# A change to a kernel

A Trainium2 kernel in raw Bass. Each change is traced through the code before it is run; then its result is given, and at the end why.

## The inputs

From the reference program:

~~~python
D_MODEL = 1024
BATCH = 1
SEQ = 256
DEPTH = 2
CTX_LEN = 256
GRID_W = 64
N_MIXERS = 4
ALPHA = (2 * DEPTH) ** 0.25
BETA = (8 * DEPTH) ** -0.25
LN_EPS = 1e-5
ATT_HEADS = 8
ATT_HEAD_DIM = D_MODEL // (2 * ATT_HEADS)
ROPE_THETA = 10000.0
Q_BLOCK = 128
POOL_WINDOWS = (2, 4, 8, 16)
POOL_GROUP = D_MODEL // len(POOL_WINDOWS)
FFT_GROUPS = 4
FFT_GROUP = D_MODEL // FFT_GROUPS
HY_BANDS = 16
HY_EMB = 2 * HY_BANDS + 1
HY_FILTER_HIDDEN = 64
HY_TARGET = 1e-2
HY_FAST = 0.3
HY_SLOW = 1.5
N_EXPERTS = 16
N_GROUPS = 4
EXPERTS_PER_GROUP = N_EXPERTS // N_GROUPS
TOP_K = 2
D_EXPERT = 1024
MOE_BLOCK = 256
kernel_name = "hybrid_diffusion_interleaved_moe_trunk"
_drawn_inputs = setup_inputs
def setup_inputs(seed: int = 0) -> dict:
    key = jax.random.key(seed)
    ks = list(jax.random.split(key, 40))
    f32 = jnp.float32
    def nrm(i, shape, s):
        return jax.random.normal(ks[i], shape, f32) * s
    nA, nB, nC, nD = n_layers_of(0), n_layers_of(1), n_layers_of(2), n_layers_of(3)
    D = D_MODEL
    return {
        "x": nrm(0, (BATCH, SEQ, D), 1.0),
        "c": nrm(1, (BATCH, D), 1.0),
        "ctx": nrm(2, (BATCH, CTX_LEN, D), 1.0),
        "c_ctx": nrm(3, (D,), 1.0),
        "mod_w": nrm(4, (DEPTH, D, 6 * D), 0.3 * D ** -0.5),
        "mod_b": nrm(5, (DEPTH, 6 * D), 0.02),
        "ln_g": 1.0 + nrm(6, (DEPTH, 2, D), 0.02),
        "ln_b": nrm(7, (DEPTH, 2, D), 0.02),
        "attn_wqkv": nrm(8, (nA, D, 3 * D), D ** -0.5),
        "attn_wo": nrm(9, (nA, D, D), BETA * D ** -0.5),
        "attn_lam": nrm(10, (nA, 4, ATT_HEAD_DIM), 0.1),
        "attn_subln": 1.0 + nrm(11, (nA, 2 * ATT_HEAD_DIM), 0.02),
        "pool_w": nrm(12, (nB, len(POOL_WINDOWS), POOL_GROUP, POOL_GROUP), BETA * POOL_GROUP ** -0.5),
        "pool_scale": 1.0 + nrm(13, (nB, D), 0.02),
        "fnet_w": nrm(14, (nC, D, D), BETA * D ** -0.5),
        "fnet_b": nrm(15, (nC, D), 0.02),
        "hy_win": nrm(16, (nD, D, 3 * D), D ** -0.5),
        "hy_bin": nrm(17, (nD, 3 * D), 0.02),
        "hy_conv_w": nrm(18, (nD, 3, 3 * D), 3 ** -0.5),
        "hy_conv_b": nrm(19, (nD, 3 * D), 0.02),
        "hy_f1": nrm(20, (nD, HY_EMB, HY_FILTER_HIDDEN), HY_EMB ** -0.5),
        "hy_fb1": nrm(21, (nD, HY_FILTER_HIDDEN), 0.02),
        "hy_f2": nrm(22, (nD, HY_FILTER_HIDDEN, HY_FILTER_HIDDEN), HY_FILTER_HIDDEN ** -0.5),
        "hy_fb2": nrm(23, (nD, HY_FILTER_HIDDEN), 0.02),
        "hy_f3": nrm(24, (nD, HY_FILTER_HIDDEN, 2 * D), 0.02),
        "hy_freq": 1.0 + nrm(25, (nD, HY_FILTER_HIDDEN), 0.02),
        "hy_skip": nrm(26, (nD, D), 0.1),
        "hy_wo": nrm(27, (nD, D, D), BETA * D ** -0.5),
        "hy_bo": nrm(28, (nD, D), 0.02),
        "router_w": nrm(29, (D, N_EXPERTS), D ** -0.5),
        "router_b": nrm(30, (N_EXPERTS,), 0.01),
        "moe_wg": nrm(31, (DEPTH, N_EXPERTS, D, D_EXPERT), D ** -0.5),
        "moe_wu": nrm(32, (DEPTH, N_EXPERTS, D, D_EXPERT), D ** -0.5),
        "moe_wd": nrm(33, (DEPTH, N_EXPERTS, D_EXPERT, D), BETA * D_EXPERT ** -0.5),
    }
def setup_inputs(seed=0):
    import zlib
    import numpy as np
    out = dict(_drawn_inputs(seed))
    spreads = {}
    factors = {}
    for name, (base, spread) in spreads.items():
        noise = np.random.default_rng([zlib.crc32(name.encode()), seed]).standard_normal(out[name].shape)
        drawn = base * np.exp(spread * noise) if base else spread * noise
        out[name] = __import__('jax').numpy.asarray(drawn.astype(out[name].dtype))
    for name, factor in factors.items():
        out[name] = (out[name] * factor).astype(out[name].dtype)
    return out
~~~

## The kernel

This version passes the check below. Parts that the changes do not touch are left out, as marked.

~~~python
import math
from contextlib import ExitStack
import concourse.bass as bass
from concourse import mybir
F32 = mybir.dt.float32
I32 = mybir.dt.int32
ALU = mybir.AluOpType
ACT = mybir.ActivationFunctionType
AX = mybir.AxisListType.X
P = 128
D = 1024
KT = D // P
TOK = 256
TT = TOK // P
NB = 512
HALF = D // 2
HEADS, HD = 8, 64
HPJ = 4
KEYS = 2 * TOK
KEYT = KEYS // P
NE, NG, EG = 16, 4, 4
SLOTS = 64
DEPTH = 2
ALPHA = (2 * DEPTH) ** 0.25
EPS = 1e-5
LAM_INIT = 0.8 - 0.6 * math.exp(-0.3 * 0)
SCALE = HD ** -0.5
NMOD = 6 * D // NB
SH1, SC1, G1, SH2, SC2, G2 = range(6)
RING = 10
SHIFT = 2
UNIT = 4096
EU = 6
BAND = P + 8
PHASE_A = ([("mod", m) for m in range(4)]
           + [(k, j) for j in range(2) for k in ("q", "k", "v")] + [("wo", 0), ("wo", 1)])
A_POS = {u: n for n, u in enumerate(PHASE_A)}
NA = len(PHASE_A)
SUMS = [(0, m) for m in range(4, NMOD)] + [(1, m) for m in range(NMOD)]
SUMS0 = NMOD - 4
NSUM = len(SUMS)
BC = [(0, m) for m in range(6)]
POOL_UNIT = NE * EU
LAYER_BASE = [0, POOL_UNIT + 1]
PAIRS = NE // 2
GROUPS = [(kind, j, t) for j in range(2) for kind, n in (("q", 2), ("k", 4), ("v", 4)) for t in range(n)]
EVAC, _n = [], {"dve": 0, "act": 0}
for _kind, _j, _t in GROUPS:
    _e = "dve" if _kind == "q" or (_kind == "k" and _t < TT) else "act"
    EVAC.append((_e, _n[_e]))
    _n[_e] += 1
QK = [g for g, (kind, _, _) in enumerate(GROUPS) if kind != "v"]
QK_N = {g: n for n, g in enumerate(QK)}
STEPS = [(j, t, h) for j in range(2) for t in range(TT) for h in range(HPJ)]
NS = len(STEPS)
FILL = {s: [] for s in range(NS + 3)}
# ... lines 57 to 60 left out
JOBS = ("lncols", "g1_0", "cols", "g1_1", "gt_0", "joint_0", "joint_1", "gt_1", "rbias")
JOB_AT = {10: (0,), 11: (1,), 12: (2, 3), 13: (4,), 14: (5,), 15: (6,), 16: (7, 8)}
JOB_BANK = (6, 6, 7, 6, 6, 7, 6, 2, 3)
C_ID, C_TRI, C_ONE, C_IOTA, C_SELL, C_SELC = (P * i for i in range(6))
C_ROW = 6 * P
C_PLUS = C_ROW + 2 * NMOD - 1
C_LT = C_PLUS + 1
C_SUM = C_LT + EG * EG
C_EPS = C_SUM + NE
C_FLAT = C_EPS + 1
C_END = C_FLAT + 1
def constants():
# ... lines 73 to 96 left out
    rope = np.ascontiguousarray(rope.reshape(TT, P, 2 * HD).transpose(1, 0, 2).reshape(P, -1))
    band = np.zeros((TOK, 4, TOK), np.float32)
    for g, win in enumerate((2, 4, 8, 16)):
        for s in range(TOK):
            lo, hi = max(s - win // 2, 0), min(s - win // 2 + win, TOK)
            band[lo:hi, g, s] = 1.0 / (hi - lo)
            band[s, g, s] -= 1.0
    c[:, C_FLAT] = np.round(band.sum(0, dtype=np.float64), 6)[0, 0]
    near = np.stack([band[0:P, :, 0:BAND], band[P:TOK, :, TOK - BAND:TOK]], 1)
    return {"consts": c, "rope": rope, "band": np.ascontiguousarray(near.reshape(P, -1))}
def trunk(nc, x, c, ctx, c_ctx, mod_w, mod_b, ln_g, ln_b, attn_wqkv, attn_wo, attn_lam, attn_subln,
          pool_w, pool_scale, router_w, router_b, moe_wg, moe_wu, moe_wd, consts, rope, band, out):
    with ExitStack() as st:
        def sb(name, n, dt=F32, p=P):
            return st.enter_context(nc.sbuf_tensor(name, [p, n], dt))
        sems = {}
        def sem(name):
            if name not in sems:
                sems[name] = st.enter_context(nc.semaphore(name))
            return sems[name]
        ring = sb("ring", RING * UNIT)
        xn = sb("xn", TT * D)
        tra = sb("tra", 2 * D)
# ... lines 120 to 132 left out
        ps = st.enter_context(nc.psum_tensor("ps", [P, 8, NB], F32))
# ... lines 134 to 145 left out
        def one(a, k, s=0):
            return a[:, s, k % 4, k // 4:k // 4 + 1]
        def xone(b, n, k):
            return xcol[:, b, n, k % 4, k // 4:k // 4 + 1]
        def slot(s):
            return ring[:, s * UNIT:(s + 1) * UNIT]
        hT = ring[:, 4 * UNIT:5 * UNIT].rearrange("p (k t) -> p k t", k=KT)
        kT = ring[:, 5 * UNIT:6 * UNIT].rearrange("p (h t) -> p h t", h=HEADS)
        vv = ring[:, 6 * UNIT:7 * UNIT].rearrange("p (t n) -> p t n", t=KEYT)
        hnat = ring[:, 6 * UNIT:7 * UNIT].rearrange("p (t n) -> p t n", t=KEYT)
        e8, e9 = 8 * UNIT, 9 * UNIT
        qT = [a.rearrange("p (h t) -> p h t", h=HPJ) for a in (ring[:, 7 * UNIT:7 * UNIT + 1024], ring[:, e9:e9 + D])]
        osb = ring[:, 7 * UNIT + 2048:8 * UNIT].rearrange("p (t n) -> p t n", t=TT)
        cin = ring[:, 7 * UNIT + 2048:8 * UNIT].rearrange("p (t n) -> p t n", t=TT)
        modc = ring[:, e8:e8 + 2 * D]
        mod = ring[:, e8 + 2 * D:e8 + 4 * D]
        nat = [ring[:, e8 + i * NB:e8 + i * NB + NB] for i in range(2)]
        rtmp = [ring[:, e8 + i * NB:e8 + i * NB + NB] for i in (2, 3)]
        gate1 = ring[:, e9 + D:e9 + 2 * D]
        small9 = ring[:, e9 + 2 * D:e9 + 3 * D]
        ybuf = ring[:, e9 + 3 * D:e9 + 4 * D]
        zbuf = [ring[:, e9:e9 + D], small9]
        pr = [work[:, b * 2 * NB:(b + 1) * 2 * NB].rearrange("p (n k) -> p n k", n=2) for b in range(2)]
        att = [tra[:, b * NB:(b + 1) * NB] for b in range(2)]
        aT = [tra[:, (2 + b) * NB:(3 + b) * NB] for b in range(2)]
        oT = [a.rearrange("p (k t) -> p k t", k=KT) for a in (ring[:, e8:e8 + D], tra[:, 0:D])]
        ropes = small9[:, 0:256].rearrange("p (t c n) -> p t c n", t=TT, c=2)
        lamb = small9[:, 256:512]
# ... lines 174 to 199 left out
        pair_b = pair[:, TT * NG * EG * EG:]
        prob = small[:, 0:32].rearrange("p (t e) -> p t e", t=TT)
        sel = small[:, 32:64].rearrange("p (t e) -> p t e", t=TT)
        wgt = small[:, 64:96].rearrange("p (t e) -> p t e", t=TT)
        rt = small[:, 128:160].rearrange("p (t e) -> p t e", t=TT)
        gs = small[:, 160:168].rearrange("p (t g) -> p t g", t=TT)
        gt2 = small[:, 168:176].rearrange("p (t g) -> p t g", t=TT)
        col = small[:, 176:186]
        def ring_slot(v):
            return (v + SHIFT) % RING, v // RING + 1
        def landed(eng, v):
            s, n = ring_slot(v)
            eng.wait_ge(sem(f"ring_loaded_{s}"), 16 * n)
        def used(eng, v):
            eng.wait_ge(sem("unit_used"), NA + v + 1)
        def early_used(eng, unit):
            eng.wait_ge(sem("unit_used"), A_POS[unit] + 1)
        def score_bank(s):
            return 0 if s in (10, 12, 14) else 2
        def group_done(eng, g):
            kind, j, t = GROUPS[g]
            if t == (1 if kind == "q" else 3):
                early_used(eng, (kind, j))
            else:
                eng.wait_ge(sem("qkv_done"), sum(1 for k2, _, t2 in GROUPS[:g + 1] if t2 != (1 if k2 == "q" else 3)))
        def mixed(eng, t, h):
            if t == 0:
                eng.wait_ge(sem("mix_done"), 2)
            else:
                early_used(eng, ("wo", h))
# ... lines 230 to 232 left out
            else:
                if h is None:
                    eng.wait_ge(sem("norm_act"), 3 * n + 3)
                eng.wait_ge(sem("norm_dve"), n + 1)
        def in_order(n, to, src):
            if n == 1:
                return to, src
            return to.rearrange("p (k f) -> p f k", k=4), src.rearrange("p (f k) -> p f k", k=4)
        def first_unit(layer, e):
            return LAYER_BASE[layer] + e * EU
        def further(eng, layer, chunk, body, first=None, end=None):
            eng.wait_ge(sem("routed"), layer + 1)
            chunks = eng.value_load(nchunk[0:1, 0:1], min_val=0, max_val=TOK // SLOTS - 1)
            with eng.If(chunks > 0):
                if first is not None:
                    first()
                with eng.Fori(0, chunks) as ci:
                    if chunk is not None:
                        chunk(ci)
                    with eng.Fori(0, NE) as e:
                        body(ci * NE + e, e)
                if end is not None:
                    end()
        def columns(w, n):
            return w[:, n * NB:(n + 1) * NB].rearrange("(k p) n -> p k n", p=P)
        def early_slot(u):
            return (u, 1) if u < 4 else (u % 2, 1 + (u - 2) // 2)
        block = st.enter_context(nc.Block())
        @block.sync
        def _(sp):
            def load(dst, src, s):
                sp.dma_start(dst, src).then_inc(s, 16)
            load(crow[0:KT], c.rearrange("a (k p) -> (a k) p", p=P), sem("c_loaded"))
            load(crow[KT:2 * KT], c_ctx.rearrange("(k p) -> k p", p=P), sem("c_loaded"))
            load(cst[:, :], consts, sem("consts_loaded"))
            for u, (kind, i) in enumerate(PHASE_A):
                if u >= 4:
                    sp.wait_ge(sem("unit_used"), u - 3 if u < 6 else u - 1)
                w, n = {"mod": (mod_w[0], i), "q": (attn_wqkv[0], i), "k": (attn_wqkv[0], 2 + i),
                        "v": (attn_wqkv[0], 4 + i), "wo": (attn_wo[0], i)}[kind]
                s, _ = early_slot(u)
                load(slot(s).rearrange("p (k n) -> p k n", k=KT), columns(w, n), sem(f"early_loaded_{s}"))
                if u == 0:
                    load(rows[0][0:NMOD, :], mod_b[0].rearrange("(m n) -> m n", n=NB), sem("rows_loaded_0"))
                if u == 3:
                    load(xn[:, :].rearrange("p (t n) -> p t n", t=TT), x[0].rearrange("(t p) n -> p t n", p=P),
                         sem("x_loaded"))
                    load(cin, ctx[0].rearrange("(t p) n -> p t n", p=P), sem("ctx_loaded"))
            def slot_free(v):
                if v < 2:
                    sp.wait_ge(sem("summed"), NSUM - 1 + v)
                elif v < 6:
                    sp.wait_ge(sem("oT_done"), 2 * TT)
                elif v == 6:
                    sp.wait_ge(sem("mix_done"), 2)
                elif v == 7:
                    normed(sp, 0, 1)
                elif v < RING:
                    sp.wait_ge(sem("unit_used"), NA - RING + v + 1)
                else:
                    used(sp, v - RING)
            def load_expert(layer, e):
                for n in range(EU):
                    v = first_unit(layer, e) + n
                    slot_free(v)
                    s, _ = ring_slot(v)
                    src = (moe_wg, moe_wu, moe_wd)[n // 2][layer, e, (n % 2) * HALF:(n % 2 + 1) * HALF, :]
                    load(slot(s).rearrange("p (k n) -> p k n", k=4), src.rearrange("(p k) n -> p k n", p=P),
                         sem(f"ring_loaded_{s}"))
            def further_loads(layer):
                def body(n, e):
                    used(sp, first_unit(layer, NE) - 1)
                    sp.wait_ge(sem(f"x{layer}_down"), n + 1)
                    for u in range(EU):
                        w = (moe_wg, moe_wu, moe_wd)[u // 2][layer]
                        src = w[bass.ds(e, 1), (u % 2) * HALF:(u % 2 + 1) * HALF, :].rearrange("e (p k) n -> p (e k) n", p=P)
                        load(slot(u).rearrange("p (k n) -> p k n", k=4), src, sem(f"x{layer}_loaded"))
                further(sp, layer, None, body, end=lambda: sp.wait_ge(sem("further_done"), layer + 1))
            for layer in range(DEPTH):
                for e in range(NE):
                    load_expert(layer, e)
                further_loads(layer)
                if layer == 0:
                    slot_free(POOL_UNIT)
                    s, _ = ring_slot(POOL_UNIT)
                    load(slot(s)[:, 0:2048].rearrange("p (k n) -> p k n", k=KT),
                         pool_w[0].rearrange("g (k p) n -> p (g k) n", p=P), sem("pool_loaded"))
                    load(slot(s)[:, 2048:2048 + TT * 4 * BAND], band, sem(f"ring_loaded_{s}"))
            for t in range(TT):
                for h in range(2):
                    sp.wait_ge(sem("out_ready"), 2 * t + h + 1)
                    load(out[0, t * P:(t + 1) * P, h * NB:(h + 1) * NB], xn[:, t * D + h * NB:t * D + (h + 1) * NB],
                         sem("stored"))
            sp.wait_ge(sem("stored"), 16 * 2 * TT)
        @block.gpsimd
        def _(pool):
            for n, (layer, m) in enumerate(SUMS):
                s = 2 + n % 2
                if n < 2:
                    pool.wait_ge(sem("unit_used"), s + 1)
                else:
                    pool.wait_ge(sem("summed"), n - 1)
                pool.dma_start(slot(s).rearrange("p (k n) -> p k n", k=KT), columns(mod_w[layer], m))\
                    .then_inc(sem(f"sum_loaded_{n % 2}"), 16)
            pool.wait_ge(sem("job_out"), 7)
            pool.wait_ge(sem("pool_loaded"), 16)
            pw = slot(ring_slot(POOL_UNIT)[0])[:, 0:2048].rearrange("p (g k n) -> p g k n", g=4, k=2)
            for g in range(4):
                gate = joint[:, g * TOK:(g + 1) * TOK].unsqueeze(1).to_broadcast([P, 2, TOK])
                nc.gpsimd.tensor_tensor(pw[:, g], pw[:, g], gate, ALU.mult).then_inc(sem("pool_gated"), 1)
        @block.tensor
        def _(pe):
            mm = nc.tensor.matmul
            def bank(b, p0=0, p1=P, n0=0, n1=NB):
                return ps[p0:p1, b, n0:n1]
            def turn_blocks(b, src, n=4):
                for k in range(n):
                    last = nc.tensor.transpose(bank(b, 0, P, k * P, k * P + P), src[:, k * P:k * P + P], ident)
                return last
            def early(unit):
                s, n = early_slot(A_POS[unit])
                pe.wait_ge(sem(f"early_loaded_{s}"), 16 * n)
                return slot(s).rearrange("p (k n) -> p k n", k=KT)
            def pick(row, m=P):
                return cst[0:NMOD, C_ID + row:C_ID + row + 1].to_broadcast([NMOD, m])
# ... lines 358 to 363 left out
            for m in range(4 + 1):
                if m < 4:
# ... lines 366 to 368 left out
                    for r in range(2):
                        for g in range(4):
                            k = 4 * r + g
                            last = mm(bank(3 * (m % 2), 32 * g, 32 * g + 32), cs[:, 32 * k:32 * k + 32], w[:, k, :],
                                      start=(r == 0), stop=(r == 1), skip_group_check=True)
                    last.then_inc(sem("unit_used"), 1)
                if m:
                    n = m - 1
# ... lines 377 to 395 left out
            for i in range(KEYT):
                pe.wait_ge(sem("hnat_ready"), i + 1)
                for b in range(2):
                    part = 2 * i + b
                    if part >= 4:
                        pe.wait_ge(sem("hT_copied"), part - 3)
                    turn_blocks(4 + part % 4, hnat[:, i, b * NB:(b + 1) * NB]).then_inc(sem("hT_done"), 1)
            pe.wait_ge(sem("hT_copied"), 2 * KEYT)
            def out_of_psum(g):
                e, n = EVAC[g]
                pe.wait_ge(sem(f"qkv_out_{e}"), n + 1)
            def group(g):
# ... lines 408 to 411 left out
                for k in range(KT):
                    last = mm(bank(g % 2), hT[:, k, t * P:t * P + P], w[:, k, :], start=(k == 0), stop=(k == KT - 1))
                last.then_inc(sem("unit_used" if t == (1 if kind == "q" else 3) else "qkv_done"), 1)
            def turn(g):
                if g in QK_N:
# ... lines 417 to 440 left out
            def turn_probs(s):
                pe.wait_ge(sem("att_ready"), s + 1)
                if s:
                    pe.wait_ge(sem("aT_copied"), s)
                turn_blocks(4, att[s % 2]).then_inc(sem("aT_done"), 1)
# ... lines 446 to 457 left out
            def turn_heads(t):
                pe.wait_ge(sem("o_normed"), t + 1)
                if t == 0:
                    pe.wait_ge(sem("job_out"), 7)
                for b in range(2):
                    turn_blocks((6, 4)[t] + b, osb[:, t, b * NB:(b + 1) * NB]).then_inc(sem("oT_done"), 1)
            def project(t, h):
                wo = early(("wo", h))
                pe.wait_ge(sem("oT_copied"), 2 * (t + 1))
                for k in range(KT):
                    last = mm(bank(2 * t + h), oT[t][:, k, :], wo[:, k, :], start=(k == 0), stop=(k == KT - 1))
                last.then_inc(sem("unit_used" if t else "mix_done"), 1)
            def columns_of(bk, sources):
                c0 = 0
# ... lines 472 to 540 left out
            NT_BANK = (4, 6, 5, 7)
            def keep_clock(bk, n):
                for _ in range(n):
                    mm(bank(bk), ident, cst[:, 0:NB], start=True, stop=True, skip_group_check=True)
            def open_sums(t, k, start):
                to = bank(2 * t + k // 4)
                to = to.rearrange("p (f k) -> p k f", k=4) if start else to.rearrange("p (k f) -> p k f", k=4)
                return mm(to[:, k % 4, :], xT8[:, k, t * P:t * P + P], ident, start=start and k % 4 == 0, stop=True,
                          skip_group_check=True)
            def route(layer):
                n = 2 * layer
                for part in range(2 * TT):
                    t, b = part // 2, part % 2
                    normed(pe, n, t, b)
                    turn_blocks(NT_BANK[part], xn[:, t * D + b * NB:t * D + (b + 1) * NB]).then_inc(sem("nT_done"), 1)
                    if part == 1:
                        keep_clock(NT_BANK[2], 3)
                keep_clock(0, 1)
# ... lines 559 to 573 left out
                    pe.wait_ge(sem("xT8_act"), (KT + 4) * layer + k + 1)
# ... lines 575 to 577 left out
                tri, every = cst[:, C_TRI:C_TRI + P], cst[:, C_ONE:C_ONE + P]
                for lhs, t, c, first, end in ((tri, 0, 0, 1, 1), (every, 0, 1, 1, 0), (tri, 1, 1, 0, 1),
                                              (every, 0, 2, 1, 0), (every, 1, 2, 0, 1)):
                    last = mm(bank(6, 0, P, NE * c, NE * c + NE), lhs, sel[:, t, :], start=bool(first), stop=bool(end),
                              skip_group_check=True)
                last.then_inc(sem("rank_done"), 1)
            def gather(bk, b, slots=P):
                for k in range(4):
                    for t in range(TT):
                        c0 = t * D + b * NB + k * P
                        last = mm(bank(bk, 0, P, k * P, k * P + slots), xn[:, c0:c0 + P], sgat[:, t, 0:slots],
                                  start=(t == 0), stop=(t == TT - 1), skip_group_check=True)
                return last
            def two_halves(b, lhs, w, k0):
                for k in range(4):
                    for h in range(2):
                        last = mm(ps[SLOTS * h:SLOTS * h + SLOTS, b, :], lhs(k0 + k), w[:, k, h * NB:(h + 1) * NB],
                                  start=(k0 + k == 0), stop=(k0 + k == KT - 1), skip_group_check=True)
                return last
            def scatter(sw):
                for t in range(TT):
                    for h in range(2):
                        last = mm(bank(2 * t + h), sw[SLOTS * h:SLOTS * h + SLOTS, t * P:t * P + P],
                                  ysb[SLOTS * h:SLOTS * h + SLOTS, :], start=False, stop=True, skip_group_check=True)
                return last
            def turn_hidden():
                every = hmid.rearrange("p (f k) -> p k f", k=4)
                for k in range(4):
                    last = nc.tensor.transpose(bank(7, 0, P, k * P, k * P + P), every[:, k, :], ident)
                return last
            def turn_weights():
                for t in range(TT):
                    last = nc.tensor.transpose(bank(4, 0, P, t * P, t * P + P), ssc[:, t, :], ident)
                return last
            def slots_in(pb, e2):
                return lambda k: xg[pb][:, k, SLOTS * e2:SLOTS * e2 + SLOTS]
            def h_tile(k):
                return hTt[:, k % 4, SLOTS * (k // 4):SLOTS * (k // 4) + SLOTS]
            def ring_unit(v):
                landed(pe, v)
                return slot(ring_slot(v)[0]).rearrange("p (k n) -> p k n", k=4)
            def last_row(bk, row):
                return mm(bank(bk), cst[32:48, C_ID + 32 + row:C_ID + 33 + row].to_broadcast([16, P]), lnrows,
                          start=True, stop=True)
            def expert(layer, e):
                q, v, pr_, e2 = NE * layer + e, first_unit(layer, e), e // 2, e % 2
                gq = 2 * PAIRS * layer
                x_in = slots_in(pr_ % 2, e2)
                pe.wait_ge(sem("xg_copied"), 4 * (gq + 2 * pr_ + 1))
                pe.wait_ge(sem("swT_copied"), q + 1)
                for b in range(2):
                    for n in range(2):
                        if e2 == 0 and (b, n) == (0, 1):
                            pe.wait_ge(sem("xg_copied"), 4 * (gq + 2 * pr_ + 2))
                        two_halves(4 + b, x_in, ring_unit(v + 2 * b + n), 4 * n).then_inc(sem("unit_used"), 1)
                if pr_ + 1 < PAIRS:
                    pe.wait_ge(sem("sgat_ready"), PAIRS * layer + pr_ + 2)
                    gather(6, e2).then_inc(sem("gather_done"), 1)
                elif layer == DEPTH - 1:
                    last_row(6, 6 + e2).then_inc(sem("lng_spread"), 1)
                pe.wait_ge(sem("h_ready"), q + 1)
                turn_hidden().then_inc(sem("hT_turned"), 1)
                if e + 1 < NE:
                    pe.wait_ge(sem("ssc_ready"), q + 2)
                    turn_weights().then_inc(sem("sw_turned"), 1)
                pe.wait_ge(sem("hTt_copied"), q + 1)
                if pr_ + 1 < PAIRS:
                    pe.wait_ge(sem("xg_copied"), 4 * (gq + 2 * (pr_ + 1) + e2 + 1))
                elif layer == DEPTH - 1:
                    pe.wait_ge(sem("lng_copied"), e2 + 1)
                for n in range(2):
                    two_halves(6, h_tile, ring_unit(v + 4 + n), 4 * n).then_inc(sem("unit_used"), 1)
                pe.wait_ge(sem("ys_ready"), q + 1)
                scatter(swT[e % 2]).then_inc(sem("scattered"), 1)
            def further_experts(layer):
                def body(n, e):
                    pe.wait_ge(sem(f"x{layer}_sel"), n + 1)
                    for b in range(2):
                        gather(6 + b, b, SLOTS)
                    turn_weights().then_inc(sem(f"x{layer}_gathered"), 1)
                    pe.wait_ge(sem(f"x{layer}_in"), n + 1)
                    pe.wait_ge(sem(f"x{layer}_loaded"), n * (16 * EU) + 16 * EU)
                    for b in range(2):
                        for u in range(2):
                            last = two_halves(4 + b, slots_in(0, 0), slot(2 * b + u).rearrange("p (k n) -> p k n", k=4),
                                              4 * u)
                    last.then_inc(sem(f"x{layer}_up"), 1)
                    pe.wait_ge(sem(f"x{layer}_h"), n + 1)
                    turn_hidden().then_inc(sem(f"x{layer}_turned"), 1)
                    pe.wait_ge(sem(f"x{layer}_hT"), n + 1)
                    for u in range(2):
                        last = two_halves(6, h_tile, slot(4 + u).rearrange("p (k n) -> p k n", k=4), 4 * u)
                    last.then_inc(sem(f"x{layer}_down"), 1)
                    pe.wait_ge(sem(f"x{layer}_ys"), n + 1)
                    scatter(swT[0]).then_inc(sem(f"x{layer}_scattered"), 1)
                def first():
                    pe.drain().then_inc(sem(f"x{layer}_down"), 1)
                    pe.drain().then_inc(sem(f"x{layer}_scattered"), 1)
                further(pe, layer, None, body, first)
                pe.drain().then_inc(sem("further_done"), 1)
            def pool_layer():
                v = POOL_UNIT
                pe.wait_ge(sem("pool_loaded"), 16)
                landed(pe, v)
                w = slot(ring_slot(v)[0])
                pw = w[:, 0:2048].rearrange("p (k n) -> p k n", k=KT)
                bd = w[:, 2048:2048 + TT * 4 * BAND].rearrange("p (t g n) -> p t g n", t=TT, g=4)
                keep_clock(5, 4)
                for t in range(TT):
                    s0 = 0 if t == 0 else TOK - BAND
                    normed(pe, 1, t)
                    for k in range(KT):
                        last = mm(bank(4 + k // 2, 0, P, k % 2 * TOK + s0, k % 2 * TOK + s0 + BAND),
                                  xn[:, t * D + k * P:t * D + k * P + P], bd[:, t, k // 2, :],
                                  start=(t == 0 and k % 2 == 0), stop=(t == 1), skip_group_check=True)
                        if t == 1 and k % 2 == 1:
                            last.then_inc(sem("poolT_done"), 1)
                for k in range(KT):
                    for t in range(TT):
                        last = nc.tensor.transpose(bank(k // 2, 0, P, k % 2 * TOK + t * P, k % 2 * TOK + t * P + P),
                                                   xn[:, t * D + k * P:t * D + k * P + P], ident)
                    if k % 2 == 1:
                        last.then_inc(sem("xT8_turned"), 1)
                pe.wait_ge(sem("pool_gated"), 4)
                for t in range(TT):
                    for h in range(2):
                        pe.wait_ge(sem("poolT_act"), 2 * h + 2)
                        pe.wait_ge(sem("poolT_dve"), 2 * h + 2)
                        if h == 0:
                            pe.wait_ge(sem("xT8_dve"), 2 * t + 2)
                        else:
                            pe.wait_ge(sem("xT8_act"), KT + 2 * t + 2)
                        for k in range(4 * h, 4 * h + 4):
                            last = mm(bank(2 * t + h, 0, P, k // 2 % 2 * TOK, (k // 2 % 2 + 1) * TOK),
                                      poolT[:, k, t * P:t * P + P], pw[:, k, :],
                                      start=(k % 4 == 0), stop=True, skip_group_check=True)
                        if (t, h) == (1, 1):
                            last.then_inc(sem("unit_used"), 1)
                        pe.wait_ge(sem("xT8_act"), KT + 2 * h + 2)
                        pe.wait_ge(sem("xT8_dve"), 2 * h + 2)
                        for k in range(4 * h, 4 * h + 4):
                            last = open_sums(t, k, False)
                        last.then_inc(sem("pooled"), 1)
            for layer in range(DEPTH):
                route(layer)
                pe.wait_ge(sem("sgat_ready"), PAIRS * layer + 1)
                for b in range(2):
# ... lines 725 to 735 left out
        def _(act):
            def bank(b, n0=0, n1=NB):
                return ps[:, b, n0:n1]
            def load(dst, src, s):
                act.dma_start(dst, src).then_inc(sem(s), 16)
            load(small9[:, 0:256], rope, "attn_small_loaded")
            load(lamb, attn_lam[0].rearrange("a b -> (a b)").partition_broadcast(P), "attn_small_loaded")
            load(subln, attn_subln[0].partition_broadcast(P), "attn_small_loaded")
            for b in range(2):
                load(rw[:, P * b:P * b + P].rearrange("p (k n) -> p k n", k=4)[:, :, 0:NE],
                     router_w[HALF * b:HALF * b + HALF, :].rearrange("(p k) n -> p k n", p=P), "router_loaded")
            load(rb[:, 0:NE], router_b.partition_broadcast(P), "router_loaded")
            load(rows[1][0:NMOD, :], mod_b[1].rearrange("(m n) -> m n", n=NB), "rows_loaded_1")
            load(rows[0][32:40, :], ln_g.rearrange("a b (m n) -> (a b m) n", n=NB), "lnrows_loaded")
            load(rows[0][40:48, :], ln_b.rearrange("a b (m n) -> (a b m) n", n=NB), "lnrows_loaded")
            act.wait_ge(sem("pscale_cleared"), 1)
            load(pscale[2 * G1:2 * G1 + 2, :], pool_scale[0].rearrange("(m n) -> m n", n=NB), "pscale_loaded")
            act.wait_ge(sem("c_loaded"), 32)
            nc.scalar.activation(csig, crow, ACT.Sigmoid).then_inc(sem("csig_ready"), 1)
            for m in range(4):
                act.wait_ge(sem("modc_done"), m + 1)
                nc.scalar.copy(modc[:, m * NB:(m + 1) * NB], bank(2 + 4 * (m % 2))).then_inc(sem("modc_ready"), 1)
            for part in range(2 * KEYT):
                i, b = part // 2, part % 2
                act.wait_ge(sem("hT_done"), part + 1)
                nc.scalar.copy(hT[:, 4 * b:4 * b + 4, i * P:i * P + P],
                               bank(4 + part % 4).rearrange("p (k t) -> p k t", k=4)).then_inc(sem("hT_copied"), 1)
            def evacuate(g):
                kind, j, t = GROUPS[g]
# ... lines 765 to 791 left out
            def heads_std(t):
                act.wait_ge(sem("ss_ready"), t + 1)
                nc.scalar.activation(ors[:, t, :], ss[:, t, :], ACT.Sqrt).then_inc(sem("ostd_ready"), 1)
            def copy_heads(t):
                for b in range(2):
                    act.wait_ge(sem("oT_done"), 2 * t + b + 1)
                    nc.scalar.copy(oT[t][:, 4 * b:4 * b + 4, :],
                                   bank((6, 4)[t] + b).rearrange("p (k t) -> p k t", k=4)).then_inc(sem("oT_copied"), 1)
# ... lines 800 to 827 left out
            def std(n, t):
                act.wait_ge(sem("var_ready"), TT * n + t + 1)
                m_ = mv[:, 6 * t:6 * t + 6]
                nc.scalar.activation(m_[:, 3:4], m_[:, 1:2], ACT.Sqrt, bias=cst[:, C_EPS:C_EPS + 1])\
                    .then_inc(sem("std_ready"), 1)
# ... lines 833 to 839 left out
            def norms(n):
                std(n, 0)
                norm(n, 0, 0)
                norm(n, 0, 1)
                std(n, 1)
                norm(n, 1, 0)
            def warm(func):
                nc.scalar.activation(mv[:, 5:6], cst[:, C_EPS:C_EPS + 1], func)
            def residual(n, k, src):
                return nc.scalar.activation(xT8[:, k, :], src, ACT.Identity, bias=xone(1, n, k), scale=xone(0, n, k))
            def gathered(layer, i, bk, b):
                act.wait_ge(sem("gather_done"), 2 * PAIRS * layer + i + 1)
                for k in range(4):
                    kk = 4 * b + k
                    nc.scalar.activation(xg[i // 2 % 2][:, kk, :], bank(bk, k * P, k * P + P), ACT.Identity,
                                         bias=one(bcol[2 * layer], kk, 1), scale=one(acol[2 * layer], kk, 1))\
                        .then_inc(sem("xg_copied"), 1)
            def expert(layer, e):
                v = first_unit(layer, e)
                used(act, v + 1)
                nc.scalar.activation(sig, bank(4), ACT.Sigmoid).then_inc(sem("sig_ready"), 1)
                if e // 2 + 1 < PAIRS:
                    gathered(layer, 2 * (e // 2 + 1) + e % 2, 6, e % 2)
                elif layer == DEPTH - 1:
                    h = e % 2
                    act.wait_ge(sem("lng_spread"), h + 1)
                    nc.scalar.copy(joint[:, h * NB:(h + 1) * NB], bank(6)).then_inc(sem("lng_copied"), 1)
            def further_experts(layer):
                def body(n, e):
                    act.wait_ge(sem(f"x{layer}_up"), n + 1)
                    nc.scalar.activation(sig, bank(4), ACT.Sigmoid).then_inc(sem(f"x{layer}_sig"), 1)
                further(act, layer, None, body)
# ... lines 872 to 883 left out
                    residual(n, k, nT[:, k, :]).then_inc(sem("xT8_act"), 1)
# ... lines 885 to 887 left out
                    residual(n, k, nT[:, k, :]).then_inc(sem("xT8_act"), 1)
# ... lines 889 to 905 left out
                            residual(1, k, bank(bk, c0, c0 + TOK)).then_inc(sem("xT8_act"), 1)
# ... lines 907 to 909 left out
        def _(dve):
            v_ = nc.vector
            chain = [0]
            def link(ins):
                chain[0] += 1
                ins.then_inc(sem("dve_chain"), 1)
                dve.wait_ge(sem("dve_chain"), chain[0])
            def bank(b, n0=0, n1=NB):
                return ps[:, b, n0:n1]
# ... lines 919 to 928 left out
            def broadcast_out(b, bk):
                layer, m = BC[b]
                dve.wait_ge(sem("bc_done"), b + 1)
                plus = 1.0 if m // 2 == SC1 else 0.0
                v_.tensor_scalar(mod[:, m * NB:(m + 1) * NB], bank(bk), plus, None, ALU.add).then_inc(sem("mod_ready"), 1)
# ... lines 934 to 944 left out
            def unit_sum(n):
                dve.wait_ge(sem(f"sum_loaded_{n % 2}"), 16 * (n // 2 + 1))
                if n >= 2:
                    dve.wait_ge(sem("row_done"), n - 1)
                w = slot(2 + n % 2).rearrange("p (k n) -> p k n", k=KT)
                acc = modp[:, (n % 2) * NB:(n % 2 + 1) * NB]
                for k in range(KT):
# ... lines 952 to 1064 left out
            def scaled_router(layer):
                four = lambda a: a[:, :].rearrange("p (h q n) -> p h q n", h=2, q=4)
                a_ = acol[2 * layer][:, 1].rearrange("p q h -> p h q").unsqueeze(3).to_broadcast([P, 2, 4, 32])
                v_.tensor_tensor(four(rwa[layer]), four(rw), a_, ALU.mult).then_inc(sem("rw_ready"), 1)
# ... lines 1069 to 1106 left out
            def spread(n, t):
                v_.bn_aggr(mv[:, 6 * t:6 * t + 2], stat[:, 12 * t:12 * t + 12]).then_inc(sem("var_ready"), 1)
            def stats(t, h, src):
                return v_.bn_stats(stat[:, 12 * t + 6 * h:12 * t + 6 * h + 6], src)
# ... lines 1111 to 1160 left out
            def rank_of(e, t):
                return small[:, bass.ds(e + (128 + NE * t), 1)]
            def pick_rows(e, e2):
                for t in range(TT):
                    last = v_.tensor_scalar(sgat[:, t, SLOTS * e2:SLOTS * e2 + SLOTS], iota[:, 0:SLOTS], rank_of(e, t), None,
                                            ALU.is_equal)
                return last
            def pick_weights(e):
                for t in range(TT):
                    last = v_.tensor_scalar(ssc[:, t, :], iota, rank_of(e, t), small[:, bass.ds(e + (64 + NE * t), 1)],
                                            ALU.is_equal, ALU.mult)
                return last
# ... lines 1173 to 1226 left out
            def weights_out(q):
                dve.wait_ge(sem("sw_turned"), q + 1)
                v_.tensor_copy(swT[q % 2], bank(4, 0, TT * P)).then_inc(sem("swT_copied"), 1)
            def expert(layer, e):
                q, v = NE * layer + e, first_unit(layer, e)
                if e % 2 == 0 and e + 2 < NE:
                    dve.wait_ge(sem("gather_done"), 2 * PAIRS * layer + e + 2)
                    pick_rows(e + 2, 0)
                    pick_rows(e + 3, 1).then_inc(sem("sgat_ready"), 1)
                if e + 1 < NE:
                    dve.wait_ge(sem("sw_turned"), q + 1)
                    pick_weights(e + 1).then_inc(sem("ssc_ready"), 1)
                dve.wait_ge(sem("sig_ready"), q + 1)
                v_.tensor_tensor(hmid, bank(4), sig, ALU.mult).then_inc(sem("silu_ready"), 1)
                dve.wait_ge(sem("silu_ready"), q + 1)
                used(dve, v + 3)
                v_.tensor_tensor(hmid, hmid, bank(5), ALU.mult).then_inc(sem("h_ready"), 1)
                dve.wait_ge(sem("hT_turned"), q + 1)
                v_.tensor_copy(work[:, NB:2 * NB], bank(7)).then_inc(sem("hTt_copied"), 1)
                if e + 1 < NE:
                    weights_out(q + 1)
                used(dve, v + 5)
                v_.tensor_tensor(ysb, bank(6), gt[layer], ALU.mult).then_inc(sem("ys_ready"), 1)
            def further_experts(layer):
                x_ = f"x{layer}_"
                ci_now = [0]
                def chunk(ci):
                    ci_now[0] = ci
                    v_.tensor_scalar(small[:, 128:160], small[:, 128:160], -float(SLOTS), None, ALU.add)\
                        .then_inc(sem(x_ + "shifted"), 1)
                def body(n, e):
                    dve.wait_ge(sem(x_ + "shifted"), ci_now[0] + 1)
                    dve.wait_ge(sem(x_ + "scattered"), n + 1)
                    pick_rows(e, 0)
                    pick_weights(e).then_inc(sem(x_ + "sel"), 1)
                    dve.wait_ge(sem(x_ + "gathered"), n + 1)
                    for k in range(KT):
                        last = v_.tensor_scalar(xg[0][:, k, 0:SLOTS], bank(6 + k // 4, k % 4 * P, k % 4 * P + SLOTS),
                                                one(acol[2 * layer], k, 1), one(bcol[2 * layer], k, 1), ALU.mult, ALU.add)
                    v_.tensor_copy(swT[0], bank(4, 0, TT * P)).then_inc(sem(x_ + "in"), 1)
                    dve.wait_ge(sem(x_ + "sig"), n + 1)
                    v_.tensor_tensor(hmid, bank(4), sig, ALU.mult).then_inc(sem(x_ + "silu"), 1)
                    dve.wait_ge(sem(x_ + "silu"), n + 1)
                    v_.tensor_tensor(hmid, hmid, bank(5), ALU.mult).then_inc(sem(x_ + "h"), 1)
                    dve.wait_ge(sem(x_ + "turned"), n + 1)
                    v_.tensor_copy(work[:, NB:2 * NB], bank(7)).then_inc(sem(x_ + "hT"), 1)
                    dve.wait_ge(sem(x_ + "down"), n + 2)
                    v_.tensor_tensor(ysb, bank(6), gt[layer], ALU.mult).then_inc(sem(x_ + "ys"), 1)
                dve.wait_ge(sem("scattered"), NE * (layer + 1))
                further(dve, layer, chunk, body, end=lambda: dve.wait_ge(sem("further_done"), layer + 1))
            def pool_layer():
                sums_norm(1, lambda t, h: None)
                for j, (what, k) in enumerate((("p", 0), ("p", 1), ("x", 0), ("x", 1), ("p", 4), ("p", 5), ("x", 4), ("x", 5))):
                    bk, c0 = k // 2, k % 2 * TOK
                    if what == "p":
                        dve.wait_ge(sem("poolT_done"), bk + 1)
                        v_.tensor_scalar(poolT[:, k, :], bank(4 + bk, c0, c0 + TOK), one(acol[1], k), flat[:, k:k + 1],
                                         ALU.mult, ALU.add).then_inc(sem("poolT_dve"), 1)
                    else:
                        dve.wait_ge(sem("xT8_turned"), bk + 1)
                        v_.tensor_scalar(xT8[:, k, :], bank(bk, c0, c0 + TOK), xone(0, 1, k), xone(1, 1, k), ALU.mult, ALU.add)\
                            .then_inc(sem("xT8_dve"), 1)
                sums_norm(2, lambda t, h: dve.wait_ge(sem("pooled"), 2 * t + h + 1))
# ... lines 1290 to 1298 left out
_INS = ["x", "c", "ctx", "c_ctx", "mod_w", "mod_b", "ln_g", "ln_b", "attn_wqkv", "attn_wo", "attn_lam", "attn_subln",
        "pool_w", "pool_scale", "router_w", "router_b", "moe_wg", "moe_wu", "moe_wd"]
def kernel(**inputs):
    import concourse.bacc as bacc
# ... lines 1303 to 1308 left out
    for name, a in given.items():
        arrays[f"in_{name}"] = a
        args.append(nc.dram_tensor(f"in_{name}", a.shape, mybir.dt.from_np(a.dtype), kind="ExternalInput").ap())
    args.append(nc.dram_tensor("out_latent", (1, TOK, D), F32, kind="ExternalOutput").ap())
# ... lines 1313 to 1316 left out
~~~

## The check

Each version is built for the chip and then run in the instruction-level simulator with its race detector on. The run must end, and the outputs must be finite and agree with the reference within bounds. A version can fail by a data race, a semaphore race, a deadlock, NaN or inf, wrong values, a read of memory that it has not written, or a refusal by the build. The simulator fills memory that was never written with NaN and refuses most reads of bytes that still belong to an earlier tile. The race detector takes semaphore waits and drains, with what follows from them, as order. Queue order serves between TensorE's matmuls and transposes, except in the row-tile case below; on another engine it does not order a compute instruction's write after an earlier compute instruction's read, whatever the distance. It also counts as data races, when nothing orders them, two engines on one PSUM bank and 32-partition quadrant, reads included; two matmuls from different row tiles of one tiling mode into one bank and quadrant; and two Pool instructions in which different Q7 cores both read or both write the same 16 partitions, the cores being counted from each operand's start partition. A wait on an engine's compute instruction covers its earlier compute instructions. Most reads of SBUF or PSUM bytes last written under another tensor's name are refused, padding included.

## Change 1, to the kernel above

~~~diff
--- before.py
+++ after.py
@@ -31,6 +31,8 @@
 SHIFT = 2
 UNIT = 4096
 EU = 6
+HALVES = 2 * RING
+PARTS = 2 * EU
 BAND = P + 8
 PHASE_A = ([("mod", m) for m in range(4)]
            + [(k, j) for j in range(2) for k in ("q", "k", "v")] + [("wo", 0), ("wo", 1)])
@@ -40,8 +42,8 @@
 SUMS0 = NMOD - 4
 NSUM = len(SUMS)
 BC = [(0, m) for m in range(6)]
-POOL_UNIT = NE * EU
-LAYER_BASE = [0, POOL_UNIT + 1]
+POOL_UNIT = NE * PARTS
+LAYER_BASE = [0, POOL_UNIT + 2]
 PAIRS = NE // 2
 GROUPS = [(kind, j, t) for j in range(2) for kind, n in (("q", 2), ("k", 4), ("v", 4)) for t in range(n)]
 EVAC, _n = [], {"dve": 0, "act": 0}
@@ -206,7 +208,9 @@
         gt2 = small[:, 168:176].rearrange("p (t g) -> p t g", t=TT)
         col = small[:, 176:186]
         def ring_slot(v):
-            return (v + SHIFT) % RING, v // RING + 1
+            return (v + 2 * SHIFT) % HALVES, v // HALVES + 1
+        def half_slot(s):
+            return ring[:, s * UNIT // 2:(s + 1) * UNIT // 2]
         def landed(eng, v):
             s, n = ring_slot(v)
             eng.wait_ge(sem(f"ring_loaded_{s}"), 16 * n)
@@ -239,7 +243,7 @@
                 return to, src
             return to.rearrange("p (k f) -> p f k", k=4), src.rearrange("p (f k) -> p f k", k=4)
         def first_unit(layer, e):
-            return LAYER_BASE[layer] + e * EU
+            return LAYER_BASE[layer] + e * PARTS
         def further(eng, layer, chunk, body, first=None, end=None):
             eng.wait_ge(sem("routed"), layer + 1)
             chunks = eng.value_load(nchunk[0:1, 0:1], min_val=0, max_val=TOK // SLOTS - 1)
@@ -278,7 +282,8 @@
                     load(xn[:, :].rearrange("p (t n) -> p t n", t=TT), x[0].rearrange("(t p) n -> p t n", p=P),
                          sem("x_loaded"))
                     load(cin, ctx[0].rearrange("(t p) n -> p t n", p=P), sem("ctx_loaded"))
-            def slot_free(v):
+            def slot_free(part):
+                v = part // 2
                 if v < 2:
                     sp.wait_ge(sem("summed"), NSUM - 1 + v)
                 elif v < 6:
@@ -290,15 +295,16 @@
                 elif v < RING:
                     sp.wait_ge(sem("unit_used"), NA - RING + v + 1)
                 else:
-                    used(sp, v - RING)
+                    used(sp, part - HALVES)
             def load_expert(layer, e):
-                for n in range(EU):
+                for n in range(PARTS):
                     v = first_unit(layer, e) + n
                     slot_free(v)
                     s, _ = ring_slot(v)
-                    src = (moe_wg, moe_wu, moe_wd)[n // 2][layer, e, (n % 2) * HALF:(n % 2 + 1) * HALF, :]
-                    load(slot(s).rearrange("p (k n) -> p k n", k=4), src.rearrange("(p k) n -> p k n", p=P),
-                         sem(f"ring_loaded_{s}"))
+                    i, k0 = n // 2, n % 2 * 2
+                    src = (moe_wg, moe_wu, moe_wd)[i // 2][layer, e, (i % 2) * HALF:(i % 2 + 1) * HALF, :]
+                    load(half_slot(s).rearrange("p (k n) -> p k n", k=2),
+                         src.rearrange("(p k) n -> p k n", p=P)[:, k0:k0 + 2, :], sem(f"ring_loaded_{s}"))
             def further_loads(layer):
                 def body(n, e):
                     used(sp, first_unit(layer, NE) - 1)
@@ -315,9 +321,10 @@
                 if layer == 0:
                     slot_free(POOL_UNIT)
                     s, _ = ring_slot(POOL_UNIT)
-                    load(slot(s)[:, 0:2048].rearrange("p (k n) -> p k n", k=KT),
-                         pool_w[0].rearrange("g (k p) n -> p (g k) n", p=P), sem("pool_loaded"))
-                    load(slot(s)[:, 2048:2048 + TT * 4 * BAND], band, sem(f"ring_loaded_{s}"))
+                    load(half_slot(s).rearrange("p (k n) -> p k n", k=KT),
+                         pool_w[0].rearrange("g (k p) n -> p (g k) n", p=P), sem(f"ring_loaded_{s}"))
+                    slot_free(POOL_UNIT + 1)
+                    load(half_slot(s + 1)[:, 0:TT * 4 * BAND], band, sem(f"ring_loaded_{s + 1}"))
             for t in range(TT):
                 for h in range(2):
                     sp.wait_ge(sem("out_ready"), 2 * t + h + 1)
@@ -335,8 +342,8 @@
                 pool.dma_start(slot(s).rearrange("p (k n) -> p k n", k=KT), columns(mod_w[layer], m))\
                     .then_inc(sem(f"sum_loaded_{n % 2}"), 16)
             pool.wait_ge(sem("job_out"), 7)
-            pool.wait_ge(sem("pool_loaded"), 16)
-            pw = slot(ring_slot(POOL_UNIT)[0])[:, 0:2048].rearrange("p (g k n) -> p g k n", g=4, k=2)
+            landed(pool, POOL_UNIT)
+            pw = half_slot(ring_slot(POOL_UNIT)[0]).rearrange("p (g k n) -> p g k n", g=4, k=2)
             for g in range(4):
                 gate = joint[:, g * TOK:(g + 1) * TOK].unsqueeze(1).to_broadcast([P, 2, TOK])
                 nc.gpsimd.tensor_tensor(pw[:, g], pw[:, g], gate, ALU.mult).then_inc(sem("pool_gated"), 1)
@@ -588,8 +595,8 @@
                         last = mm(bank(bk, 0, P, k * P, k * P + slots), xn[:, c0:c0 + P], sgat[:, t, 0:slots],
                                   start=(t == 0), stop=(t == TT - 1), skip_group_check=True)
                 return last
-            def two_halves(b, lhs, w, k0):
-                for k in range(4):
+            def two_halves(b, lhs, w, k0, count=4):
+                for k in range(count):
                     for h in range(2):
                         last = mm(ps[SLOTS * h:SLOTS * h + SLOTS, b, :], lhs(k0 + k), w[:, k, h * NB:(h + 1) * NB],
                                   start=(k0 + k == 0), stop=(k0 + k == KT - 1), skip_group_check=True)
@@ -615,7 +622,7 @@
                 return hTt[:, k % 4, SLOTS * (k // 4):SLOTS * (k // 4) + SLOTS]
             def ring_unit(v):
                 landed(pe, v)
-                return slot(ring_slot(v)[0]).rearrange("p (k n) -> p k n", k=4)
+                return half_slot(ring_slot(v)[0]).rearrange("p (k n) -> p k n", k=2)
             def last_row(bk, row):
                 return mm(bank(bk), cst[32:48, C_ID + 32 + row:C_ID + 33 + row].to_broadcast([16, P]), lnrows,
                           start=True, stop=True)
@@ -626,10 +633,10 @@
                 pe.wait_ge(sem("xg_copied"), 4 * (gq + 2 * pr_ + 1))
                 pe.wait_ge(sem("swT_copied"), q + 1)
                 for b in range(2):
-                    for n in range(2):
-                        if e2 == 0 and (b, n) == (0, 1):
+                    for n in range(4):
+                        if e2 == 0 and (b, n) == (0, 2):
                             pe.wait_ge(sem("xg_copied"), 4 * (gq + 2 * pr_ + 2))
-                        two_halves(4 + b, x_in, ring_unit(v + 2 * b + n), 4 * n).then_inc(sem("unit_used"), 1)
+                        two_halves(4 + b, x_in, ring_unit(v + 4 * b + n), 2 * n, 2).then_inc(sem("unit_used"), 1)
                 if pr_ + 1 < PAIRS:
                     pe.wait_ge(sem("sgat_ready"), PAIRS * layer + pr_ + 2)
                     gather(6, e2).then_inc(sem("gather_done"), 1)
@@ -645,8 +652,8 @@
                     pe.wait_ge(sem("xg_copied"), 4 * (gq + 2 * (pr_ + 1) + e2 + 1))
                 elif layer == DEPTH - 1:
                     pe.wait_ge(sem("lng_copied"), e2 + 1)
-                for n in range(2):
-                    two_halves(6, h_tile, ring_unit(v + 4 + n), 4 * n).then_inc(sem("unit_used"), 1)
+                for n in range(4):
+                    two_halves(6, h_tile, ring_unit(v + 8 + n), 2 * n, 2).then_inc(sem("unit_used"), 1)
                 pe.wait_ge(sem("ys_ready"), q + 1)
                 scatter(swT[e % 2]).then_inc(sem("scattered"), 1)
             def further_experts(layer):
@@ -677,11 +684,11 @@
                 pe.drain().then_inc(sem("further_done"), 1)
             def pool_layer():
                 v = POOL_UNIT
-                pe.wait_ge(sem("pool_loaded"), 16)
                 landed(pe, v)
-                w = slot(ring_slot(v)[0])
-                pw = w[:, 0:2048].rearrange("p (k n) -> p k n", k=KT)
-                bd = w[:, 2048:2048 + TT * 4 * BAND].rearrange("p (t g n) -> p t g n", t=TT, g=4)
+                landed(pe, v + 1)
+                s, _ = ring_slot(v)
+                pw = half_slot(s).rearrange("p (k n) -> p k n", k=KT)
+                bd = half_slot(s + 1)[:, 0:TT * 4 * BAND].rearrange("p (t g n) -> p t g n", t=TT, g=4)
                 keep_clock(5, 4)
                 for t in range(TT):
                     s0 = 0 if t == 0 else TOK - BAND
@@ -711,7 +718,7 @@
                             last = mm(bank(2 * t + h, 0, P, k // 2 % 2 * TOK, (k // 2 % 2 + 1) * TOK),
                                       poolT[:, k, t * P:t * P + P], pw[:, k, :],
                                       start=(k % 4 == 0), stop=True, skip_group_check=True)
-                        if (t, h) == (1, 1):
+                        if t == 1:
                             last.then_inc(sem("unit_used"), 1)
                         pe.wait_ge(sem("xT8_act"), KT + 2 * h + 2)
                         pe.wait_ge(sem("xT8_dve"), 2 * h + 2)
@@ -856,7 +863,7 @@
                         .then_inc(sem("xg_copied"), 1)
             def expert(layer, e):
                 v = first_unit(layer, e)
-                used(act, v + 1)
+                used(act, v + 3)
                 nc.scalar.activation(sig, bank(4), ACT.Sigmoid).then_inc(sem("sig_ready"), 1)
                 if e // 2 + 1 < PAIRS:
                     gathered(layer, 2 * (e // 2 + 1) + e % 2, 6, e % 2)
@@ -1239,13 +1246,13 @@
                 dve.wait_ge(sem("sig_ready"), q + 1)
                 v_.tensor_tensor(hmid, bank(4), sig, ALU.mult).then_inc(sem("silu_ready"), 1)
                 dve.wait_ge(sem("silu_ready"), q + 1)
-                used(dve, v + 3)
+                used(dve, v + 7)
                 v_.tensor_tensor(hmid, hmid, bank(5), ALU.mult).then_inc(sem("h_ready"), 1)
                 dve.wait_ge(sem("hT_turned"), q + 1)
                 v_.tensor_copy(work[:, NB:2 * NB], bank(7)).then_inc(sem("hTt_copied"), 1)
                 if e + 1 < NE:
                     weights_out(q + 1)
-                used(dve, v + 5)
+                used(dve, v + 11)
                 v_.tensor_tensor(ysb, bank(6), gt[layer], ALU.mult).then_inc(sem("ys_ready"), 1)
             def further_experts(layer):
                 x_ = f"x{layer}_"
~~~

### Trace

1. Hunks in order.
 - Constants: `HALVES` = 20, `PARTS` = 12, `POOL_UNIT` = 16·12 = 192, `LAYER_BASE` = [0, 194].
 - `ring_slot` now counts half slots, `half_slot` is new, and `first_unit` steps by `PARTS`.
 - `slot_free(part)` halves its argument for the early cases and uses `part - HALVES` for the rest.
 - `load_expert` makes 12 loads of [128, 2, 1024] instead of 6 of [128, 4, 1024].
 - Pool load: `pool_w` goes to half slot s and `band` to s+1. The semaphore `pool_loaded` is gone.
 - GpSimd waits on `landed(pool, POOL_UNIT)` and views the half slot.
 - `two_halves` takes `count`, and `ring_unit` returns a half slot.
 - `expert` on PE: 4 + 4 + 4 groups, 12 increments of `unit_used`.
 - `pool_layer` on PE: two landings, and `unit_used` is incremented when `t == 1`, twice.
 - ACT waits `used(v + 3)`; DVE waits `used(v + 7)` and `used(v + 11)`.

2. Slots and load counts. `(v + 2 * SHIFT) % HALVES` is (v+4)%20. Parts 0, 1 go to half slots 4, 5, the old slot 2. Part 16 goes to half slot 0 and part 19 to 3. Any 20 consecutive parts visit each half slot once, so `v // HALVES + 1` is the load number. Part 192 goes to half slot 196%20 = 16, load 10; part 193 to 17, load 10. `s * UNIT // 2` is 2048s, so half slot 16 begins at 32768 = 8·4096, the old slot 8. The last half slot ends at 40960 = RING·UNIT. The geometry holds.

3. Is the first fill still guarded? Parts 0 to 3 wait `summed` 36 and 37 through `v = part // 2`. Parts 4 to 11 wait `oT_done`, 12 and 13 wait `mix_done`, 14 and 15 wait `normed`, and 16 to 19 wait `unit_used` ≥ 11 or 12. Each half takes the wait of its old unit. Part 20 waits `used(0)`, i.e. 13, after the PE group that read part 0. `normed` is partly left out, but its call is unchanged.

4. Do the weights match their activation rows? For n = 0..3, i = 0,0,1,1 and k0 = 0,2,0,2, all from `moe_wg`. PE calls `two_halves(..., 2 * n, 2)`, rows k 0-1, 2-3, 4-5, 6-7. Row half 1 with k0 = 0 is global k = 4, as in the old layout. Parts 4..7 give i = 2, 3 (`moe_wu`), and 8..11 give i = 4, 5 (`moe_wd`). `start` fires only at k0+k = 0 and `stop` at 7. The matching is right. The `xg_copied` wait for the upper four columns was at n = 1 of 2 and is now at n = 2 of 4, just before k = 4: closed.

5. Consumer waits. Gate sums end at part v+3, up sums at v+7, down sums at v+11. ACT reads bank 4 after `used(act, v + 3)`, DVE reads bank 5 after v+7 and bank 6 after v+11. Layer 0 expert 0: 12+4, 12+8, 12+12. Layer 0 expert 15 ends at 12+192 = 204. All agree.

6. Further experts. `used(sp, first_unit(layer, NE) - 1)` is 191, value 204, for layer 0; for layer 1 it is 194+192-1 = 385, value 398. PE total by then: 12 + 192 + pool increments + 192. With two pool increments that is 398. These calls keep `slot(u)` and the default `count=4`, and six whole slots are loaded, as before.

7. Pool loads. `pool_w` has 8·256 = 2048 elements, filling half slot 16 exactly. `band` has 2·4·136 = 1088, within half slot 17. GpSimd waits `ring_loaded_16` ≥ 160, and the pool load is its tenth increment. PE waits both halves before reading, and `pool_gated` ≥ 4 before reading the gated `pw`. Arrival is in order.

8. Does the release of those two halves follow their last reads? The old code released the whole slot once, after (t, h) = (1, 1). Now:
 `if t == 1:` / `last.then_inc(sem("unit_used"), 1)`.
 Starting from 204, the group (1, 0) raises `unit_used` to 205 and (1, 1) raises it to 206. Group h reads `for k in range(4 * h, 4 * h + 4)` of `pw[:, k, :]`. So 205 is reached when t = 1 has read only k = 0..3; group (1, 1) still has to read k = 4..7, columns 1024..2047 of half slot 16.

9. Who waits for 205? The part that reuses half slot 16 after 192 is part 212: (212+4)%20 = 16. It is layer 1, e = 1, n = 6, since 194+12+6 = 212. `slot_free(212)` has v = 106, hence `used(sp, 192)`: `unit_used` ≥ 12+193 = 205. SP then issues `load(half_slot(s)..., ...)` over all 2048 columns per partition. Part 213 reuses half slot 17 and waits 206, which is safe because the band is read before all the projections. Only `pw` is exposed.

10. Can another wait on SP hold part 212 back? Before it SP issues parts 194 to 211, whose waits go up to `used(191)` = 204, all met when layer 0's experts finish. `further_loads(0)` waits `routed` 1 and, if chunks exist, `further_done` 1, both before the pool layer. Nothing between mentions `pooled`, `poolT_dve` or anything later than (1, 0). So SP reaches the 205 wait early and is released at once by (1, 0).

11. Can PE order close it? After (1, 0)'s increment PE waits for `xT8` values, runs four `open_sums` matmuls, then waits `poolT_act` ≥ 4 and `poolT_dve` ≥ 4 before the (1, 1) matmuls. Those waits hold back the reader, not the DMA. In-order matmuls say nothing about a DMA already released by an earlier matmul's completion. The Trainium skill's DMA page gives the author completion semaphores for ordering; here none leads from the (1, 1) matmuls to part 212's write. The read and the write are unordered on the same bytes.

12. Remaining places. 20 `ring_loaded_*` names replace 10 and `pool_loaded` goes, a net gain of 9 against the 256 on the core, of which some are reserved; the printed names stay below that. Each ring semaphore's next load waits on the PE group that already waited for the previous load, so counts cannot mix. The DMA operands are [128, 2, 1024] on both sides, with no cast and no second partition step. `route` is partly left out, but the increments and waits of `unit_used` that decide this are printed.

13. Weighing. Slot arithmetic, weight mapping and consumer waits hold, and the final count of 398 agrees, so no hang is expected. The fault is the early release at (1, 0): part 212's DMA writes half slot 16 while PE has yet to read `pw` k = 4..7. It exists on every schedule, because only happens-before order counts. Wrong values could follow if the transfer landed early, but the race detector should report the unordered access first. Forecast: a data race in the pool layer between SP's load and PE's last projection.

Verdict before the run: it fails with a data race (chance of passing: 4 in 100).

### Result

The version failed with a data race.

~~~text
RaceCondition: Single-core race (core 0)
WRITE(ring) without proper synchronization with prior op READ(ring) which is PE instruction #1733, but this WRITE is only synchronized with PE instructions through #1728. The current op is SDMA packets on HWDGE queue of SP (qSPDynamicHW) engines 0,1,2,3,4,5,6,7,8,9,10,11,12,13,14,15 (#230 on engine 0).
Prior Instruction I-3481 :  PE Matmult wait:S[xT8_act]>=12 out=[dt.float32@ps_set+1536:[[4096, 128], [1, 256]]] in=[dt.float32@ring_set+33792:[[40960, 128], [1, 256]], dt.float32@tra_set+1152:[[2048, 128], [1, 128]]] start_tensor_calc=True stop_tensor_calc=True tile_size=(128, 128) tile_position=(0, 0) 
Current Instruction I-556 :  SP DMACopy wait:S[unit_used]>=205 out=[dt.float32@ring_set+32768:[[40960, 128], [1, 2048]]] in=[dt.float32@in_moe_wu_set+18350080:[[4096, 128], [1, 2048]]] queue=qSPDynamicHW mode=Copy oob_is_err=True cce_op=AluOpType.bypass single_packet=False ant_dge_precooked=True  update:S[ring_loaded_16]+=16
~~~

## Trying a fix

Steps 8 to 11 found this. PE #1733, writing `ps_set+1536`, is group (1, 1), k = 4, reading `ring_set+33792`. SP's write is part 212 (i = 3 of `moe_wu`), released by `unit_used` ≥ 205. Put both increments behind (1, 1)'s matmuls, keeping 206 in total.

~~~diff
--- before.py
+++ after.py
@@ -719,6 +719,7 @@
                                       poolT[:, k, t * P:t * P + P], pw[:, k, :],
                                       start=(k % 4 == 0), stop=True, skip_group_check=True)
-                        if t == 1:
+                        if (t, h) == (1, 1):
                             last.then_inc(sem("unit_used"), 1)
+                            pe.drain().then_inc(sem("unit_used"), 1)
                         pe.wait_ge(sem("xT8_act"), KT + 2 * h + 2)
                         pe.wait_ge(sem("xT8_dve"), 2 * h + 2)
~~~

The k = 7 matmul of group (1, 1) now raises `unit_used` to 205, so part 212 follows every read of `pw`; the drain raises it to 206 for part 213. Layer 1 still starts from 206 and ends at 398, so consumer waits keep their values. The drain waits only for matmuls whose inputs are ready, so no cycle appears. A fault hidden behind the first in layer 1 is the remaining risk; the printed counts show none. Chance of passing: 91 in 100.

The patched version passed the check.

The run confirms that 205 now follows the last read of `pw` and that no further fault shows; the patched version was not run on a chip. The patch cures the fault. It gives up the release of a pool half at (1, 0), and the drain holds PE before (1, 1)'s `open_sums`. With `band` as part 192 and `pw` as 193, the first increment could stay at (1, 0).

## Why change 1 failed

The rule comes from the message: a WRITE(ring) must be ordered after the prior READ(ring). Before change 1 a single increment stood at `if (t, h) == (1, 1):`, behind every read of the slot, so its one release covered the pool weights and the band together.

On a chip nothing orders the DMA against those reads either. The Trainium skill's DMA page has semaphore waits done by the issuing sequencer before dispatch, so 205 frees the transfer. Expert weights could replace `pw` rows; the actual timing is not run.

The trace in hindsight. The forecast was right, by the true cause. Steps 8, 9 and 11 decided it, and they hold: the early count, the part that waits for it, and the lack of any PE wait that holds that DMA back. One pair of numbers in step 3 is false: `SUMS` holds 8 + 12 = 20 entries, so `NSUM - 1 + v` makes parts 0 to 3 wait `summed` 19 and 20, not 36 and 37. The forecast does not rest on it. The failing run settles that SP's 205 wait has no later PE order behind it. The pass of the patched version, which keeps the total of two pool increments, bears out step 6's total of 398. Step 12's semaphore total rested partly on printed names only, and the build did reach the simulator. `normed` and `route` were left unguessed and did not matter.

To carry over. When a ring slot is split and its one release becomes several, match each count with the slot part it frees. Then check that every read of that part, and every write into it, comes before that increment, since a loop over output halves need not follow the split of the buffer.
